# Re-plan of the SBUF overlay: `kcT` and `k_out` move into the K/V region, and a placeholder reservation is dropped

A Trainium2 kernel in raw Bass, reviewed for correctness before it was run.

## The reference

~~~python
import math
import jax, jax.numpy as jnp
from jax import lax
import numpy as np
D_MODEL = 1024
BATCH = 1
SEQ = 128
DEPTH = 2
DEC_BATCH = 1
DEC_SEQ = 512
PAST_LEN = 128
GRID_W = 64
HEAD_DIM = 64
N_HEADS = 8
N_KV_HEADS = 2
GROUP = N_HEADS // N_KV_HEADS
ATTN_W = N_HEADS * HEAD_DIM
KV_W = N_KV_HEADS * HEAD_DIM
WINDOW = 128
BLOCK = 128
HY_W = 512
FILT_EMB = 33
FILT_BANDS = (FILT_EMB - 1) // 2
FILT_HIDDEN = 64
D_FF = 2816
CONV_W = 3
ROPE_BASE = 10000.0
LN_EPS = 1e-5
DEEPNORM_ALPHA = (2 * DEPTH) ** 0.25
DEEPNORM_BETA = (8 * DEPTH) ** -0.25
IN_COLS = ATTN_W + 2 * KV_W + 3 * HY_W + 2 * D_MODEL
SPLITS = [ATTN_W, ATTN_W + KV_W, ATTN_W + 2 * KV_W, ATTN_W + 2 * KV_W + 3 * HY_W,
          ATTN_W + 2 * KV_W + 3 * HY_W + D_MODEL]
kernel_name = 'hybrid_dit_swa_hyena_deepnorm_step'
def layer_norm(x, g, b):
    xf = x.astype(jnp.float32)
    mu = jnp.mean(xf, axis=-1, keepdims=True)
    var = jnp.mean(jnp.square(xf - mu), axis=-1, keepdims=True)
    y = (xf - mu) * lax.rsqrt(var + LN_EPS) * g.astype(jnp.float32) + b.astype(jnp.float32)
    return y.astype(x.dtype)
def centred_dwconv(x, w, b):
    L = x.shape[1]
    xp = jnp.pad(x, ((0, 0), (1, 1), (0, 0)))
    return xp[:, :L] * w[0] + xp[:, 1:L + 1] * w[1] + xp[:, 2:] * w[2] + b
def axial_rope(x):
    L = x.shape[1]
    rows = L // GRID_W
    r, col = jnp.meshgrid(jnp.arange(rows), jnp.arange(GRID_W), indexing='ij')
    pos = jnp.stack([r.reshape(-1), col.reshape(-1)], axis=-1).astype(jnp.float32)
    half = HEAD_DIM // 2
    inv_freq = 1.0 / (ROPE_BASE ** (jnp.arange(0, half, 2, dtype=jnp.float32) / half))
    ang = pos[:, :, None] * inv_freq
    ang = jnp.stack([ang, ang], axis=-2).reshape(L, HEAD_DIM)
    cos = jnp.cos(ang)[None, :, None, :]
    sin = jnp.sin(ang)[None, :, None, :]
    xf = x.astype(jnp.float32)
    xa = xf.reshape(x.shape[:-1] + (2, 2, HEAD_DIM // 4))
    rot = jnp.stack([-xa[..., 1, :], xa[..., 0, :]], axis=-2).reshape(x.shape)
    return (xf * cos + rot * sin).astype(x.dtype)
def softmax_with_sink(logits, sink):
    s = sink[None, :, :, None, None]
    m = jnp.maximum(jnp.max(logits, axis=-1, keepdims=True), s)
    e = jnp.exp(logits - m)
    return e / (jnp.sum(e, axis=-1, keepdims=True) + jnp.exp(s - m))
def context_attention(q, k, v, sink):
    B, Lc = q.shape[:2]
    nb = Lc // BLOCK
    qb = q.reshape(B, nb, BLOCK, N_KV_HEADS, GROUP, HEAD_DIM).transpose(1, 0, 2, 3, 4, 5)
    s_sink = sink.reshape(N_KV_HEADS, GROUP).astype(jnp.float32)
    kf = k.astype(jnp.float32)
    vf = v.astype(jnp.float32)
    scale = HEAD_DIM ** -0.5
    def one_block(qblk):
        logits = jnp.einsum('bqkgd,bskd->bkgqs', qblk.astype(jnp.float32), kf) * scale
        p = softmax_with_sink(logits, s_sink)
        return jnp.einsum('bkgqs,bskd->bqkgd', p, vf)
    out = lax.map(one_block, qb)
    return out.transpose(1, 0, 2, 3, 4, 5).reshape(B, Lc, ATTN_W).astype(q.dtype)
def latent_attention(q, k, v, k_ctx, v_ctx, sink):
    B, L = q.shape[:2]
    Lc = k_ctx.shape[1]
    nb = L // BLOCK
    span = BLOCK + 2 * WINDOW
    qb = q.reshape(B, nb, BLOCK, N_KV_HEADS, GROUP, HEAD_DIM).transpose(1, 0, 2, 3, 4, 5)
    kp = jnp.pad(k.astype(jnp.float32), ((0, 0), (WINDOW, WINDOW), (0, 0), (0, 0)))
    vp = jnp.pad(v.astype(jnp.float32), ((0, 0), (WINDOW, WINDOW), (0, 0), (0, 0)))
    kc = k_ctx.astype(jnp.float32)
    vc = v_ctx.astype(jnp.float32)
    s_sink = sink.reshape(N_KV_HEADS, GROUP).astype(jnp.float32)
    scale = HEAD_DIM ** -0.5
    def one_block(args):
        bi, qblk = args
        start = bi * BLOCK
        kb = lax.dynamic_slice_in_dim(kp, start, span, axis=1)
        vb = lax.dynamic_slice_in_dim(vp, start, span, axis=1)
        qpos = start + jnp.arange(BLOCK)
        kpos = start - WINDOW + jnp.arange(span)
        mask = (jnp.abs(qpos[:, None] - kpos[None, :]) <= WINDOW) & (kpos >= 0)[None, :] & (kpos < L)[None, :]
        qf = qblk.astype(jnp.float32)
        l_ctx = jnp.einsum('bqkgd,bskd->bkgqs', qf, kc) * scale
        l_band = jnp.einsum('bqkgd,bskd->bkgqs', qf, kb) * scale
        l_band = jnp.where(mask[None, None, None], l_band, -jnp.inf)
        p = softmax_with_sink(jnp.concatenate([l_ctx, l_band], axis=-1), s_sink)
        return (jnp.einsum('bkgqs,bskd->bqkgd', p[..., :Lc], vc)
                + jnp.einsum('bkgqs,bskd->bqkgd', p[..., Lc:], vb))
    out = lax.map(one_block, (jnp.arange(nb), qb))
    return out.transpose(1, 0, 2, 3, 4, 5).reshape(B, L, ATTN_W).astype(q.dtype)
def hyena_decay_rates():
    target = 1e-2
    max_decay = math.log(target) / 0.3
    min_decay = math.log(target) / 1.5
    return jnp.abs(jnp.linspace(min_decay, max_decay, HY_W, dtype=jnp.float32))
def hyena_filters(L, lp):
    t = jnp.linspace(0.0, 1.0, L, dtype=jnp.float32)[:, None]
    w = 2.0 * math.pi * jnp.arange(L, dtype=jnp.float32) / L
    f = jnp.linspace(1e-4, FILT_BANDS - 1, FILT_BANDS, dtype=jnp.float32)
    zr = w[:, None] * f[None, :]
    feats = jnp.concatenate([t, jnp.cos(zr), -jnp.sin(zr)], axis=-1)
    h = jnp.sin(lp['filt_freq1'].astype(jnp.float32) * (feats @ lp['filt_w1'].astype(jnp.float32) + lp['filt_b1'].astype(jnp.float32)))
    h = jnp.sin(lp['filt_freq2'].astype(jnp.float32) * (h @ lp['filt_w2'].astype(jnp.float32) + lp['filt_b2'].astype(jnp.float32)))
    h = (h @ lp['filt_w3'].astype(jnp.float32)).reshape(L, 2, HY_W)
    window = jnp.exp(-t * hyena_decay_rates()[None, :])
    return h * window[:, None, :]
def bidir_long_conv(u, h, bias):
    L, C = u.shape[1], u.shape[2]
    g = jnp.concatenate([h[:, 0], jnp.zeros((1, C), jnp.float32), h[:0:-1, 1]], axis=0)
    U = jnp.fft.rfft(u, n=2 * L, axis=1)
    G = jnp.fft.rfft(g, n=2 * L, axis=0)
    y = jnp.fft.irfft(U * G[None], n=2 * L, axis=1)[:, :L]
    return y + u * bias
def hyena_branch(z, lp):
    z = centred_dwconv(z, lp['hy_conv_w'], lp['hy_conv_b'])
    x0, x1, u = jnp.split(z, 3, axis=-1)
    h = hyena_filters(z.shape[1], lp)
    y = bidir_long_conv((x1 * u).astype(jnp.float32), h, lp['hy_bias'].astype(jnp.float32))
    return x0 * y.astype(z.dtype)
def conv_ffn(h, lp):
    gate, val = jnp.split(h @ lp['w_up'], 2, axis=-1)
    gate = centred_dwconv(gate, lp['ffn_conv_w'], lp['ffn_conv_b'])
    return (jax.nn.gelu(gate, approximate=False) * val) @ lp['w_down']
def trunk_layer(x, cond, lp, ctx_k=None, ctx_v=None):
    mod = jax.nn.silu(cond) @ lp['w_ada'] + lp['b_ada']
    sh1, sc1, g1, sh2, sc2, g2 = jnp.split(mod[:, None, :], 6, axis=-1)
    B, L, _ = x.shape
    h = x * (1.0 + sc1) + sh1
    q, k, v, z_hy, gate_a, gate_b = jnp.split(h @ lp['w_in'], SPLITS, axis=-1)
    q = q.reshape(B, L, N_HEADS, HEAD_DIM)
    k = k.reshape(B, L, N_KV_HEADS, HEAD_DIM)
    v = v.reshape(B, L, N_KV_HEADS, HEAD_DIM)
    if ctx_k is None:
        attn = context_attention(q, k, v, lp['attn_sink'])
    else:
        attn = latent_attention(axial_rope(q), axial_rope(k), v, ctx_k, ctx_v, lp['attn_sink'])
    hy = hyena_branch(z_hy, lp)
    merged = jax.nn.sigmoid(gate_a) * (attn @ lp['w_pa']) + jax.nn.sigmoid(gate_b) * (hy @ lp['w_pb'])
    x = layer_norm(DEEPNORM_ALPHA * x + g1 * (merged @ lp['w_out']), lp['ln1_g'], lp['ln1_b'])
    ffn = conv_ffn(x * (1.0 + sc2) + sh2, lp)
    x = layer_norm(DEEPNORM_ALPHA * x + g2 * ffn, lp['ln2_g'], lp['ln2_b'])
    return x, k, v
def setup_inputs(seed: int = 0) -> dict:
    key = jax.random.key(seed)
    ks = jax.random.split(key, 32)
    def nrm(k, shape, scale):
        return jax.random.normal(k, shape, jnp.float32) * scale
    return {
        'x_prompt': nrm(ks[0], (BATCH, SEQ, D_MODEL), 1.0),
        'x_sample': nrm(ks[1], (DEC_BATCH, DEC_SEQ, D_MODEL), 1.0),
        'cache_k': nrm(ks[2], (DEC_BATCH, DEPTH, PAST_LEN, N_KV_HEADS, HEAD_DIM), 1.0),
        'cache_v': nrm(ks[3], (DEC_BATCH, DEPTH, PAST_LEN, N_KV_HEADS, HEAD_DIM), 1.0),
        'c': nrm(ks[4], (DEC_BATCH, D_MODEL), 1.0),
        'c_ctx': nrm(ks[5], (D_MODEL,), 1.0),
        'w_ada': nrm(ks[6], (DEPTH, D_MODEL, 6 * D_MODEL), D_MODEL ** -0.5),
        'b_ada': nrm(ks[7], (DEPTH, 6 * D_MODEL), 0.01),
        'w_in': nrm(ks[8], (DEPTH, D_MODEL, IN_COLS), D_MODEL ** -0.5),
        'attn_sink': nrm(ks[9], (DEPTH, N_HEADS), 1.0),
        'hy_conv_w': nrm(ks[10], (DEPTH, CONV_W, 3 * HY_W), CONV_W ** -0.5),
        'hy_conv_b': nrm(ks[11], (DEPTH, 3 * HY_W), 0.01),
        'filt_w1': nrm(ks[12], (DEPTH, FILT_EMB, FILT_HIDDEN), FILT_EMB ** -0.5),
        'filt_b1': nrm(ks[13], (DEPTH, FILT_HIDDEN), 0.01),
        'filt_freq1': 1.0 + nrm(ks[14], (DEPTH, FILT_HIDDEN), 0.01),
        'filt_w2': nrm(ks[15], (DEPTH, FILT_HIDDEN, FILT_HIDDEN), FILT_HIDDEN ** -0.5),
        'filt_b2': nrm(ks[16], (DEPTH, FILT_HIDDEN), 0.01),
        'filt_freq2': 1.0 + nrm(ks[17], (DEPTH, FILT_HIDDEN), 0.01),
        'filt_w3': nrm(ks[18], (DEPTH, FILT_HIDDEN, 2 * HY_W), FILT_HIDDEN ** -0.5),
        'hy_bias': nrm(ks[19], (DEPTH, HY_W), 1.0),
        'w_pa': nrm(ks[20], (DEPTH, ATTN_W, D_MODEL), ATTN_W ** -0.5),
        'w_pb': nrm(ks[21], (DEPTH, HY_W, D_MODEL), HY_W ** -0.5),
        'w_out': nrm(ks[22], (DEPTH, D_MODEL, D_MODEL), D_MODEL ** -0.5 * DEEPNORM_BETA),
        'ln1_g': 1.0 + nrm(ks[23], (DEPTH, D_MODEL), 0.01),
        'ln1_b': nrm(ks[24], (DEPTH, D_MODEL), 0.01),
        'w_up': nrm(ks[25], (DEPTH, D_MODEL, 2 * D_FF), D_MODEL ** -0.5),
        'ffn_conv_w': nrm(ks[26], (DEPTH, CONV_W, D_FF), CONV_W ** -0.5),
        'ffn_conv_b': nrm(ks[27], (DEPTH, D_FF), 0.01),
        'w_down': nrm(ks[28], (DEPTH, D_FF, D_MODEL), D_FF ** -0.5 * DEEPNORM_BETA),
        'ln2_g': 1.0 + nrm(ks[29], (DEPTH, D_MODEL), 0.01),
        'ln2_b': nrm(ks[30], (DEPTH, D_MODEL), 0.01),
    }
def reference(x_prompt, x_sample, cache_k, cache_v, c, c_ctx, w_ada, b_ada, w_in, attn_sink,
              hy_conv_w, hy_conv_b, filt_w1, filt_b1, filt_freq1, filt_w2, filt_b2, filt_freq2,
              filt_w3, hy_bias, w_pa, w_pb, w_out, ln1_g, ln1_b, w_up, ffn_conv_w, ffn_conv_b,
              w_down, ln2_g, ln2_b):
    y_prompt = x_prompt
    y_sample = x_sample
    keys, values = [], []
    for l in range(DEPTH):
        lp = {
            'w_ada': w_ada[l], 'b_ada': b_ada[l], 'w_in': w_in[l], 'attn_sink': attn_sink[l],
            'hy_conv_w': hy_conv_w[l], 'hy_conv_b': hy_conv_b[l],
            'filt_w1': filt_w1[l], 'filt_b1': filt_b1[l], 'filt_freq1': filt_freq1[l],
            'filt_w2': filt_w2[l], 'filt_b2': filt_b2[l], 'filt_freq2': filt_freq2[l],
            'filt_w3': filt_w3[l], 'hy_bias': hy_bias[l],
            'w_pa': w_pa[l], 'w_pb': w_pb[l], 'w_out': w_out[l], 'ln1_g': ln1_g[l], 'ln1_b': ln1_b[l],
            'w_up': w_up[l], 'ffn_conv_w': ffn_conv_w[l], 'ffn_conv_b': ffn_conv_b[l],
            'w_down': w_down[l], 'ln2_g': ln2_g[l], 'ln2_b': ln2_b[l],
        }
        y_prompt, k_l, v_l = trunk_layer(y_prompt, c_ctx[None, :], lp)
        keys.append(k_l)
        values.append(v_l)
        y_sample, _, _ = trunk_layer(y_sample, c, lp, cache_k[:, l], cache_v[:, l])
    new_cache_k = jnp.stack(keys, axis=1)
    new_cache_v = jnp.stack(values, axis=1)
    return (y_prompt, y_sample, new_cache_k, new_cache_v)
_drawn_inputs = setup_inputs
def setup_inputs(seed=0):
    import zlib
    import numpy as np
    out = dict(_drawn_inputs(seed))
    spreads = {}
    factors = {'cache_k': 8.0,
     'cache_v': 7.622,
     'attn_sink': 8.0,
     'filt_freq1': 6.267,
     'filt_freq2': 3.875,
     'ln1_g': 3.356,
     'ln1_b': 2.882,
     'ffn_conv_b': 8.0,
     'ln2_g': 3.355,
     'ln2_b': 8.323}
    for name, (base, spread) in spreads.items():
        noise = np.random.default_rng([zlib.crc32(name.encode()), seed]).standard_normal(out[name].shape)
        drawn = base * np.exp(spread * noise) if base else spread * noise
        out[name] = __import__('jax').numpy.asarray(drawn.astype(out[name].dtype))
    for name, factor in factors.items():
        out[name] = (out[name] * factor).astype(out[name].dtype)
    return out
~~~

## The kernel before

This version passed the check below.

Parts that the change does not touch are left out, as marked.

~~~python
import math
from contextlib import ExitStack
import numpy as np
import concourse.bass as bass
from concourse import mybir
F32 = mybir.dt.float32
F32R = mybir.dt.float32r
BF16 = mybir.dt.bfloat16
ACT = mybir.ActivationFunctionType
ALU = mybir.AluOpType
P = 128
D_MODEL, DEPTH = 1024, 2
SEQ, DEC_SEQ, PAST = 128, 512, 128
HD, NH, NKV = 64, 8, 2
HY_W, D_FF = 512, 2816
ALPHA = (2 * DEPTH) ** 0.25
LN_EPS = 1e-5
KD = D_MODEL // P
NB = (SEQ + DEC_SEQ) // P
ROW = SEQ + DEC_SEQ + 4
HALF = ROW // 2
C0, L0 = 1, SEQ + 3
CTX, LAT = slice(C0, C0 + SEQ), slice(L0, L0 + DEC_SEQ)
NFF = D_FF // P
FH = NFF // 2
NHY = HY_W // P
CHUNK = 2048
ADA_STEPS = 6 * D_MODEL // 256
ADA_FIRST = 2 * D_MODEL // 256
ADA_GROUP = D_MODEL // 256
DOWN_W = FH * P
F0_BLOCKS, F1_BLOCKS = 14, 16
GEMM = ([("q", 0), ("q", 1), ("k", 0), ("v", 0)] + [("z", i) for i in range(6)]
        + [("F", 1), ("F", 0), ("I", 0), ("F", 1), ("I", 1)]
        + [x for m in range(KD) for x in (("gate", m), ("proj", m))]
        + [("out", i) for i in range(4)]
        + [("up", j) for j in range(FH)] + [("down", m) for m in range(KD)]
        + [("up", FH + j) for j in range(FH)] + [("down", KD + m) for m in range(KD)])
NG = len(GEMM)
WIDTH = {"q": 2048, "k": 1024, "v": 1024, "z": 2048, "gate": 2048, "proj": 1024, "out": 2048,
         "up": 2048, "down": DOWN_W}
WG = [g for g in range(NG) if GEMM[g][0] not in "FI"]
def width(g):
    kind, i = GEMM[g]
    if kind == "F":
        return (F0_BLOCKS, F1_BLOCKS)[i] * P
    return CHUNK if kind == "I" else WIDTH[kind]
def stream():
    order = [(0, "ada", s) for s in range(ADA_FIRST)]
    for layer in range(DEPTH):
        for g in range(NG):
            order.append((layer, "g", g))
            if layer == 0:
                order += [(to, "ada", s) for to, s in ADA_SLOTS.get(g - 1, [])]
    return order
def at_g(kind, i=0, nth=0):
    return [g for g in range(NG) if GEMM[g] == (kind, i)][nth]
ADA_LATER = [(0, s) for s in range(ADA_FIRST, ADA_STEPS)] + [(1, s) for s in range(ADA_STEPS)]
ADA_SLOTS = {}
_due = list(ADA_LATER)
for _m in range(KD):
    _n = 1 + _m % 2
    ADA_SLOTS[at_g("gate", _m)], _due = _due[:_n], _due[_n:]
for _g in ([at_g("up", _j) for _j in range(2, FH)] + [at_g("down", _m) for _m in range(KD)]
           + [at_g("up", _j) for _j in range(FH, 2 * FH)]):
    ADA_SLOTS[_g], _due = _due[:1], _due[1:]
assert not _due and DEPTH == 2
PAR = {}
NPAR = 0
for _name, _n in (("b_ada", 48), ("hy_w", 36), ("hy_b", 12), ("hy_bias", 4), ("ln1_g", 8),
                  ("ln1_b", 8), ("ln2_g", 8), ("ln2_b", 8), ("ff_w", 66), ("ff_b", 22),
                  ("sink", 8), ("cache_k", 128), ("cache_v", 128)):
    PAR[_name] = NPAR
    NPAR += _n
FEAT = 33
NT = 2 * (SEQ + DEC_SEQ)
PAIRS = 5
SH1, SC1, G1, SH2, SC2, G2 = (8 * _i for _i in range(6))
KEYS = [[("own", 0, 1)], [("lat", 0, 2), ("ctx", 0, 1)], [("ctx", 0, 1), ("lat", 0, 3)],
        [("ctx", 0, 1), ("lat", 1, 3)], [("ctx", 0, 1), ("lat", 2, 2)]]
MASK_AT = [0, 2, 0, 0, 0]
TWO_PI_PARTS = (6.28125, 0.0019350051879882812, 3.0199159819120541e-07)
MAGIC = 12582912.0
KV_SPACE = 3 * HY_W
EVENTS = dict(
    params_in=16, trig_in=16, w3_in=16, win_in=16 * 4, mod_done=6, w_hi=NG, w_split=NG,
    h_hi=5 * KD, h_ready=4 * KD, hg_ready=KD, x_scaled=2 * KD,
    qkv_mm=10, qkv_out=10, rot_mm=5, rot_out=5, vt_mm=2, vt_out=4,
    z_mm=12, z_raw=12, z_acc=12, z_out=12, xu_ready=4,
    qk_mm=40, qk_out=40, soft_m=5, exp_out=40,
    pt_mm=40, pt_act=20, pt_dve=20, pv_mm=40, osb_out=5, ot_mm=5, at_hi=5, at_lo=5,
    filt_mm=10, filt_out=10, gs_src=10, gs_hi=10, gs_ready=10, gsp_mm=10, gsp_out=10,
    ut_mm=5, ut_out=5, us_src=4, us_hi=9, us_ready=9, usp_mm=10, usp_out=10,
    y_src=10, y_hi=10, y_ready=10, cinv_mm=1, cinv_out=1, linv_mm=4, hy_src=4, hy_hi=4, hy_ready=4,
    gate_mm=16, gate_out=16, proj_mm=16, proj_out=16, m_src=8, m_hi=8, m_ready=8,
    out_mm=16, out_out=16, up_mm=48, up_raw=24, up_acc=24, up_taps=22, up_gelu=22, up_out=22,
    act_hi=22, act_ready=22, down_mm=32, down_out=32, sq_out=22, sum1_out=16, sum2_out=16,
    mean_mm=4, mean_sq=4, stat_mm=4, ln_var=4, ln_sqrt=4, ln_rstd=4, ln_mid=4 * KD, ln_norm=4 * KD,
    mod_ffn=1, pads_h=3, pads_at=1, kv_dma=32, dve_order=1, act_order=1, pool_order=1,
)
CREDIT = dict(w_split=2, down_mm=2, m_ready=1)
H_FFN, H_NEXT = 2 * KD, 4 * KD
def half(h):
    return slice(HALF * h, HALF * (h + 1))
def groups(h):
    return ((0, C0, C0 + SEQ), (1, L0, HALF)) if h == 0 else ((1, HALF, ROW - 1),)
def out_i(m, h):
    return 2 * m + 1 + h if m < 4 else m + 5 + 4 * h
def down_i(hf, m, h):
    return 16 * hf + (2 * m + 1 + h if hf == 0 or m < 6 else m + 7 + 2 * h)
def sq_i(w, m, h):
    if w == 0:
        return m + 1 + (4 * h if m >= 4 else 0)
    return 12 + m + 1 + (2 * h if m >= 6 else 0)
def sum_i(w, m, h):
    if w == 0:
        return m + (3 * h if m >= 4 else 0)
    return 9 + m + (h if m >= 6 else 0)
class Counts:
    def __init__(self, order):
        self.order = order
        self.layer, self.n = 0, {}
    def start(self, layer):
        self.layer = layer
    def raised(self, event):
        self.n[event] = self.n.get(event, 0) + 1
        return 1
    def slot_of(self, g):
        return (self.layer * NG + g) % 2
    def due(self, event, n):
        return self.layer * EVENTS[event] + CREDIT.get(event, 0) + n
    def prev(self, event, n):
        return (self.layer - 1) * EVENTS[event] + CREDIT.get(event, 0) + n
    def now(self, event):
        return CREDIT.get(event, 0) + self.n[event]
    def end(self):
        for e, n in self.n.items():
            assert e == self.order or n == DEPTH * EVENTS[e], (e, n, EVENTS[e])
def _program(nc, A):
    st = ExitStack()
    sem = {n: st.enter_context(nc.semaphore(n)) for n in EVENTS}
    for n in ("raw0", "raw1", "ada_mm", "row_first", "col_mm", "ada_t",
              "cond_rows_in", "cond_rows", "b_next_in", "cond_in", "x_in", "consts_in", "x_zero",
              "cond_ready", "mod_next", "aff_ffn", "aff_next", "x_norm", "x_tr", "x_row", "mlp_mm", "mlp_arg", "mlp_sin", "mlp_order", "mask_done",
              "y_mm", "y_out", "y_out_act", "y_dma"):
        sem[n] = st.enter_context(nc.semaphore(n))
    def sb(name, shape, dt=F32, where=st):
        return where.enter_context(nc.sbuf_tensor(name, shape, dt))
    x = sb("x", [P, KD, ROW])
    raw = [sb(f"w_raw{i}", [P, CHUNK]) for i in range(2)]
    whi = [sb(f"w_hi{i}", [P, CHUNK], F32R) for i in range(2)]
    wlo = [sb(f"w_lo{i}", [P, CHUNK], F32R) for i in range(2)]
    par = sb("par", [P, -(-NPAR // 16) * 16])
    ident = sb("ident", [P, P])
    rot = sb("rot", [P, P])
    ones = sb("ones", [P, P])
    mask = sb("mask", [P, 5 * P], BF16)
    h2T = sb("h2T", [P, NT])
    cs = sb("cs", [P, KD, 2])
    mod = sb("mod", [P, 48, 2])
    small = sb("small", [P, 128])
    crow = sb("cond_by_row", [P, 2, D_MODEL])
    with ExitStack() as s:
        trig = sb("trig", [P, 2, DEC_SEQ], F32, s)
    with ExitStack() as s:
        prod = sb("prod", [P, 2, HY_W], F32, s)
    with ExitStack() as s:
        hsrc = sb("h_src_rows", [P, 2, ROW], F32, s)
    with ExitStack() as s:
        sb("trig_space", [P, 2 * DEC_SEQ], F32, s)
        sb("mod_rows", [P, 2, P], F32, s)
    gates = sb("gates", [P, 2, ROW])
    with ExitStack() as s:
        rows0 = sb("mod_rows_first", [P, 4 * ADA_GROUP, P], F32, s)
        xin = sb("x_in", [P, NB, D_MODEL], F32, s)
        feat = sb("feat", [FEAT, NT], F32, s)
        mask_in = sb("mask_in", [P, 5 * P], F32, s)
        w1 = sb("w1", [FEAT, P], F32, s)
        w2 = sb("w2", [P, P], F32, s)
        h1T = sb("h1T", [P, NT], F32, s)
    with ExitStack() as s:
        yout = sb("y_rows", [P, NB, D_MODEL], F32, s)
    with ExitStack() as s:
        vhi = sb("v_hi", [P, 10, HY_W], F32R, s)
        vlo = sb("v_lo", [P, 10, HY_W], F32R, s)
    hhi = sb("h_hi", [P, KD, ROW], F32R)
    hlo = sb("h_lo", [P, KD, ROW], F32R)
    with ExitStack() as s:
        with ExitStack() as s2:
            q = sb("q", [P, 4, ROW], F32, s2)
        ath = sb("attn_hi", [P, 4, ROW], F32R, s)
        with ExitStack() as s2:
            k = sb("k", [P, 1, ROW], F32, s2)
            vtok = sb("v_tok", [P, NB, P], F32, s2)
        with ExitStack() as s2:
            send = sb("filter_sums_end", [P, 2, HY_W], F32, s2)
            dreg = sb("d_block", [P, HY_W], F32, s2)
        with ExitStack() as s2:
            us = sb("u_spec", [P, 2, HY_W], F32, s2)
            uctx = sb("u_context", [P, HY_W], F32, s2)
        sb("k_v_space", [P, KV_SPACE], F32, s)
        atl = sb("attn_lo", [P, 4, ROW], F32R, s)
        with ExitStack() as s2:
            mlpv = sb("mlp_vec", [P, 4], F32, s2)
            turns2 = sb("sine_turns", [P, HY_W], F32, s2)
        x0c = sb("x0c", [P, NHY, ROW], F32, s)
        xu = sb("xu", [P, NHY, ROW], F32, s)
        with ExitStack() as s2:
            sc = sb("scores", [P, NH, 4 * P], F32, s2)
            pt = sb("p_t", [P, 2, 4 * P], F32, s2)
            osb = sb("o_sb", [P, 4 * P], F32, s2)
            kcT = sb("kcT", [P, P], F32, s2)
            kout = sb("k_out", [P, P], F32, s2)
            zt = sb("z_rows", [P, 2, ROW], F32, s2)
            ca = sb("z_acc", [P, 2, ROW], F32, s2)
            w3 = sb("w3", [P, 2 * HY_W], F32, s2)
        with ExitStack() as s2:
            hyh = sb("hy_hi", [P, NHY, ROW], F32R, s2)
            hyl = sb("hy_lo", [P, NHY, ROW], F32R, s2)
        with ExitStack() as s2:
            gsp = sb("g_spec", [P, PAIRS, 2, HY_W], F32, s2)
            with ExitStack() as s3:
                filt = sb("filter_blocks", [P, 6, HY_W], F32, s3)
            with ExitStack() as s3:
                ureg = sb("u_blocks", [P, 4, HY_W], F32, s3)
                ufold = sb("u_fold", [P, 4, HY_W], F32, s3)
            yhi = sb("y_hi", [P, 2, 2, HY_W], F32R, s2)
            ylo = sb("y_lo", [P, 2, 2, HY_W], F32R, s2)
    with ExitStack() as s:
        sb("attn_space", [P, 4 * ROW], F32, s)
        with ExitStack() as s2:
            mlb = sb("merged_lo_end", [P, 2, ROW], F32R, s2)
        sb("k_v_space2", [P, KV_SPACE], F32, s)
        with ExitStack() as s2:
            m2_mid = sb("mean_squares", [P, ROW], F32, s2)
        sb("attn_lo_space", [P, 4 * ROW], F32, s)
        mhi = sb("merged_hi", [P, KD, ROW], F32R, s)
        sb("hy_space", [P, 8 * ROW], F32, s)
        mla = sb("merged_lo", [P, KD - 2, ROW], F32R, s)
    with ExitStack() as s:
        sums = sb("sums", [P, 2, ROW], F32, s)
        sq = sb("squares", [P, 2, ROW], F32, s)
        acth = sb("act_hi", [P, FH, ROW], F32R, s)
        actl = sb("act_lo", [P, FH, ROW], F32R, s)
        gz = sb("gate_rows", [P, 2, ROW], F32, s)
        ga = sb("gate_acc", [P, 2, ROW], F32, s)
        with ExitStack() as s2:
            sb("cond_space", [P, 2, D_MODEL], F32, s2)
        m2_last = sb("mean_squares_end", [P, ROW], F32, s)
    ssum = [filt[:, 0, :], filt[:, 1, :], send[:, 0, :], send[:, 1, :]]
    def mlo(d):
        return mla[:, d, :] if d < KD - 2 else mlb[:, d - KD + 2, :]
    gp = st.enter_context(nc.psum_tensor("gemm_psum", [P, 4, 512], F32))
    ax = st.enter_context(nc.psum_tensor("aux_psum", [P, 4, 512], F32))
    def y_banks(b):
        return (gp, ax)[b // 2 % 2][:, 2 * (b % 2):2 * (b % 2) + 2, :]
    def pair(i):
        return gp[:, 2 * (i % 2):2 * (i % 2) + 2, 0:HALF]
    mlp_bank = lambda lay, n: ax[:, (n + 1) % 3, :] if lay else (gp[:, 2, :], gp[:, 3, :], ax[:, 0, :])[n]
    ADA_AT = 384
    def two(row):
        return row.rearrange("p (a b) -> p a b", a=2)
    def tok(b):
        at = C0 if b == 0 else L0 + P * (b - 1)
        return slice(at, at + P)
    AG1, AG2 = small[:, 64:64 + 2 * KD], small[:, 64 + 2 * KD:64 + 4 * KD]
    scf = sc[:, :, :].rearrange("p a b -> p (a b)")
    vrow = scf[:, 0:ROW]
    parc = lambda name, i: par[:, PAR[name] + i:PAR[name] + i + 1]
    cache_k = par[:, PAR["cache_k"]:PAR["cache_k"] + P]
    cache_v = par[:, PAR["cache_v"]:PAR["cache_v"] + P]
    f32 = lambda ap: ap.bitcast(F32)
    TILES, last_read, n_of = [], [], {}
    for g, (kind, i) in enumerate(GEMM):
        for c in range({"F": 0, "I": 0, "k": 1, "v": 1, "down": 1}.get(kind, 2)):
            TILES.append((g, c))
            n = n_of[kind] = n_of.get(kind, 0) + 1
            last_read.append({
                "q": ("qkv_out", n + 4), "k": ("qkv_out", 9), "v": ("qkv_out", 10), "z": ("z_acc", n),
                "gate": ("gate_out", n), "proj": ("proj_out", n), "out": ("out_out", out_i(n - 1, 1)),
                "up": (("up_acc", (n + 1) // 2 + 2), ("up_out", n // 2))[c],
                "down": ("down_out", down_i((n - 1) // KD, (n - 1) % KD, 1))}[kind])
    n_of, chunk_done = {}, []
    for kind, i in GEMM:
        if kind in "FI":
            chunk_done.append(None)
        elif kind in "qkv":
            chunk_done.append(("qkv_mm", {"q": 6 + 2 * i, "k": 9, "v": 10}[kind]))
        elif kind == "out":
            chunk_done.append(("out_mm", out_i(2 * i + 1, 1)))
        elif kind == "up":
            chunk_done.append(("up_mm", 2 * i + 6))
        elif kind == "down":
            chunk_done.append(("down_mm", down_i(i // KD, i % KD, 1)))
        else:
            ev = kind + "_mm"
            n_of[ev] = n_of.get(ev, 0) + 2
            chunk_done.append((ev, n_of[ev]))
    gF = at_g("F", 1)
    STREAM = stream()
    STEP = {item: n for n, item in enumerate(STREAM)}
    chunk_done[gF:gF + 5] = [("gsp_mm", 4), ("cinv_mm", 1), ("linv_mm", 2), ("usp_mm", 10), ("linv_mm", 4)]
    G_V = [(0, 1), (2, 3), (4, 5), (6, 7, 8, 9), (6, 7, 8, 9)]
    U_V = [(0, 0)] + G_V[1:]
    GSP_PAIRS = [3, 4, 0, 1, 2]
    Y_SLOT = [0, 1, 0, 1, 0]
    GS_V = [0, 1, 6, 7, 8, 9, 2, 3, 4, 5]
    US_V = [6, 7, 8, 9, 0, 2, 3, 4, 5]
    key_blocks = [[(kd, f + i) for kd, f, m in ks for i in range(m)] for ks in KEYS]
    mm, tr = nc.tensor.matmul, nc.tensor.transpose
    block = st.enter_context(nc.Block())
    @block.sync
    def _(sp):
        lane = Counts(None)
        due = lane.due
        sp.dma_start(cs[:, :, :], A["cond"]).then_inc(sem["cond_in"], 16)
        for n, (L, what, i) in enumerate(STREAM):
            lane.start(L)
            if n == 2:
                sp.dma_start(ident[:, :], A["ident"]).then_inc(sem["x_in"], 16)
                sp.dma_start(xin[:, 0, :], A["x_prompt"][0]).then_inc(sem["x_in"], 16)
                sp.dma_start(xin[:, 1:NB, :], A["x_sample"][0].rearrange("(b p) d -> p b d", p=P))\
                    .then_inc(sem["x_in"], 16)
                for dst, src in ((feat, "feat"), (w1, "w1"), (w2, "w2"), (mlpv, "mlpv"), (rot, "rot"),
                                 (ones, "ones"), (mask_in, "mask")):
                    sp.dma_start(dst[:, :], A[src]).then_inc(sem["consts_in"], 16)
            if n >= 2:
                before = STREAM[n - 2]
                if before[1] == "ada" and before[0] == 0 and before[2] < ADA_FIRST:
                    sp.wait_ge(sem["ada_mm"], 2 * (before[2] + 1))
                elif before[1] == "ada":
                    sp.wait_ge(sem["ada_t"], 4 * (ADA_LATER.index((before[0], before[2])) + 1))
                else:
                    sp.wait_ge(sem["w_split"], NG * before[0] + CREDIT["w_split"] + before[2] + 1)
            if what == "ada":
                src, w = A["ada"][i] if L == 0 and i < ADA_FIRST else A["ada_t"][L, i], CHUNK
            elif GEMM[i][0] in "FI":
                src, w = A["".join(map(str, GEMM[i]))], width(i)
            else:
                src, w = A["w_" + GEMM[i][0]][L, GEMM[i][1]], width(i)
            sp.dma_start(raw[n % 2][:, 0:w], src).then_inc(sem[f"raw{n % 2}"], 16)
        for b in range(NB):
            sp.wait_ge(sem["y_out"], b + 1)
            sp.wait_ge(sem["y_out_act"], b + 1)
            dst = A["y_prompt"][0] if b == 0 else A["y_sample"][0, P * (b - 1):P * b, :]
            sp.dma_start(dst, yout[:, b, :]).then_inc(sem["y_dma"], 16)
        sp.wait_ge(sem["y_dma"], 16 * NB)
    @block.tensor
    def _(pe):
        pe.sem_inc(sem["down_mm"], CREDIT["down_mm"])
        def ada(t):
            n = STEP[(0, "ada", t // 2)]
            pe.wait_ge(sem[f"raw{n % 2}"], 16 * (n // 2 + 1))
            for kk in range(KD):
                last = mm(gp[0:2, t % 2, ADA_AT:ADA_AT + P], cs[:, kk, :],
                          raw[n % 2][:, P * (KD * (t % 2) + kk):P * (KD * (t % 2) + kk + 1)],
                          start=kk == 0, stop=kk == KD - 1)
            last.then_inc(sem["ada_mm"], 1)
        pe.wait_ge(sem["cond_ready"], 1)
        for t in range(4):
            if t >= 2:
                pe.wait_ge(sem["row_first"], t - 1)
            ada(t)
        pe.wait_ge(sem["x_in"], 16 * 3)
        for d in range(KD):
            if d >= 2:
                pe.wait_ge(sem["x_row"], 2 * (d - 1))
            for b in range(NB):
                o = ax[:, 2 * (d % 2), 0:P] if b == 0 else ax[:, 2 * (d % 2) + 1, P * (b - 1):P * b]
                last = tr(o, xin[:, b, P * d:P * (d + 1)], ident[:, :])
            last.then_inc(sem["x_tr"], 1)
        cols = [(0, 512), (512, 1024), (1024, NT)]
        pe.wait_ge(sem["consts_in"], 16 * 7)
        for n, (a, b) in enumerate(cols):
            if n == 2:
                pe.wait_ge(sem["x_row"], 16)
            mm(mlp_bank(0, n)[:, 0:b - a], w1[:, :], feat[:, a:b], start=True, stop=True).then_inc(sem["mlp_mm"], 1)
            for t in range(4 + 2 * n, 6 + 2 * n):
                pe.wait_ge(sem["row_first"], t - 1)
                ada(t)
        for t in range(10, 4 * ADA_GROUP):
            pe.wait_ge(sem["row_first"], t - 1)
            ada(t)
        for t in range(4 * ADA_GROUP):
            pe.wait_ge(sem["row_first"], t + 1)
            tr(ax[:, 3, 2 * t:2 * t + 2], rows0[0:2, t, :], ident[0:2, 0:2]).then_inc(sem["col_mm"], 1)
        for n, (a, b) in enumerate(cols):
            pe.wait_ge(sem["mlp_sin"], n + 1)
            mm(mlp_bank(1, n)[:, 0:b - a], w2[:, :], h1T[:, a:b], start=True, stop=True).then_inc(sem["mlp_mm"], 1)
        lane = Counts(None)
        due, raised, now, slot_of = lane.due, lane.raised, lane.now, lane.slot_of
        def tile(g, c, blocks, off, moving, event, ready=None):
            t = TILES.index((g, c))
            if t >= 2:
                ev, n = last_read[t - 2]
                pe.wait_ge(sem[ev], due(ev, n))
            s = slot_of(g)
            for kk in range(blocks):
                if ready:
                    ready(kk)
                for n, (w, lo) in enumerate(((whi[s], False), (whi[s], True), (wlo[s], False))):
                    for hf in range(2):
                        last = mm(gp[:, 2 * (t % 2) + hf, 0:HALF],
                                  w[:, off + P * kk:off + P * (kk + 1)],
                                  moving(kk, lo)[:, hf * HALF:(hf + 1) * HALF],
                                  start=kk == 0 and n == 0, stop=kk == blocks - 1 and n == 2)
            last.then_inc(sem[event], raised(event))
        def tile_half(g, c, blocks, off, moving, event, hf, ready=None):
            t, s = TILES.index((g, c)), slot_of(g)
            for kk in range(blocks):
                if ready:
                    ready(kk)
                for n, (w, lo) in enumerate(((whi[s], False), (whi[s], True), (wlo[s], False))):
                    last = mm(gp[:, 2 * (t % 2) + hf, 0:HALF],
                              w[:, off + P * kk:off + P * (kk + 1)], moving(kk, lo)[:, half(hf)],
                              start=kk == 0 and n == 0, stop=kk == blocks - 1 and n == 2)
            last.then_inc(sem[event], raised(event))
        def tile_both(g, c, blocks, off, moving, event, ready=None):
            t = TILES.index((g, c))
            if t >= 2:
                ev, n = last_read[t - 2]
                pe.wait_ge(sem[ev], due(ev, n))
            s = slot_of(g)
            for kk in range(blocks):
                if ready:
                    ready(kk)
                for n, (w, lo) in enumerate(((whi[s], False), (whi[s], True), (wlo[s], False))):
                    for hf in range(2):
                        last = mm(gp[:, 2 * (t % 2) + hf, 0:HALF],
                                  w[:, off + P * kk:off + P * (kk + 1)], moving(kk, lo)[:, half(hf)],
                                  start=kk == 0 and n == 0, stop=kk == blocks - 1 and n == 2)
                        if kk == blocks - 1 and n == 2:
                            last.then_inc(sem[event], raised(event))
        def opening(g0, event, banks, free, base, between):
            for hf in range(2):
                for p_ in range(2):
                    g = g0 + p_
                    s = slot_of(g)
                    if hf == 0:
                        pe.wait_ge(sem["w_split"], due("w_split", g + 1))
                    free(hf, p_)
                    for kk in range(KD):
                        if p_ == 0:
                            pe.wait_ge(sem["h_ready"], due("h_ready", base + KD * hf + kk + 1))
                        for c in range(2):
                            for n, (w, lo) in enumerate(((whi[s], False), (whi[s], True), (wlo[s], False))):
                                last = mm(banks(c, p_, hf), w[:, P * (KD * c + kk):P * (KD * c + kk + 1)],
                                          (hlo if lo else hhi)[:, kk, half(hf)],
# ... lines 449 to 476 left out
        def qk(b, n0, n1):
            for n in range(n0, n1):
# ... lines 479 to 486 left out
                for kd, f, m in KEYS[b]:
                    rhs = {"own": lambda: k[pr, 0, CTX], "ctx": lambda: kcT[pr, :],
                           "lat": lambda: k[pr, 0, L0 + P * f:L0 + P * (f + m)]}[kd]()
                    last = mm(ax[:, n % 4, at:at + P * m], q[pr, j, tok(b)], rhs, start=True, stop=True)
# ... lines 491 to 723 left out
    def _(act):
# ... lines 725 to 781 left out
        def mean_square(w, h):
            act.wait_ge(sem["mean_mm"], due("mean_mm", 2 * w + h + 1))
            run((m2_mid, m2_last)[w][:, half(h)], ax[:, h, 0:HALF], ACT.Square, scale=1 / D_MODEL)\
                .then_inc(sem["mean_sq"], raised("mean_sq"))
        def root_rows(w, h):
# ... lines 787 to 814 left out
        for L in range(DEPTH):
# ... lines 816 to 852 left out
            for i in range(6):
# ... lines 854 to 867 left out
                if i == 0:
# ... lines 869 to 871 left out
                    run(vtok[:, 0, :], ax[:, 2, 0:P], ACT.Copy).then_inc(sem["vt_out"], raised("vt_out"))
                    run(kcT[:, :], ax[:, 2, P:2 * P], ACT.Copy).then_inc(sem["vt_out"], raised("vt_out"))
                    run(kout[:, :], ax[:, 2, 2 * P:3 * P], ACT.Copy).then_inc(sem["vt_out"], raised("vt_out"))
                if i:
                    tpv(i - 1)
# ... lines 877 to 1046 left out
    def _(dve):
        lane = Counts("dve_order")
        due, raised, now, slot_of = lane.due, lane.raised, lane.now, lane.slot_of
        V = nc.vector
        TT, TS, STT = V.tensor_tensor, V.tensor_scalar, V.scalar_tensor_tensor
# ... lines 1052 to 1086 left out
        def ada_t(to, c):
# ... lines 1088 to 1090 left out
            for t in (2 * c, 2 * c + 1):
                for gr in range(2):
# ... lines 1093 to 1097 left out
                    V.tensor_tensor_reduce(out=ax[:, 2 * gr:2 * gr + 2, :].rearrange("p a b -> p (a b)"),
                                           in0=raw[n % 2][:, D_MODEL * (t % 2):D_MODEL * (t % 2 + 1)],
                                           in1=crow[:, gr, :], scale=1.0, scalar=0.0, op0=ALU.mult,
                                           op1=ALU.add, accum_out=dst).then_inc(sem["ada_t"], 1)
# ... lines 1102 to 1217 left out
        def sum2(w, m, h=None):
# ... lines 1219 to 1222 left out
            if m == 1:
                STT(sums[:, 1, cols_], sums[:, 1, cols_], LN_EPS * D_MODEL / P, sq[:, 1, cols_], ALU.add, ALU.add)\
                    .then_inc(sem["sum2_out"], raised("sum2_out"))
            else:
                TT(sums[:, 1, cols_], sums[:, 1, cols_], sq[:, m % 2, cols_], ALU.add).then_inc(sem["sum2_out"], raised("sum2_out"))
        def ln_rstd(w, h):
            dve.wait_ge(sem["stat_mm"], due("stat_mm", 2 * w + h + 1))
            dve.wait_ge(sem["mean_sq"], due("mean_sq", 2 * w + h + 1))
            r = ax[:, 2 + h, 0:HALF]
            STT(r, r, 1 / D_MODEL, (m2_mid, m2_last)[w][:, half(h)], ALU.mult, ALU.subtract)\
                .then_inc(sem["dve_order"], raised("dve_order"))
            dve.wait_ge(sem["dve_order"], now("dve_order"))
# ... lines 1235 to 1239 left out
        def centre(w, h, d):
            STT(x[:, d, half(h)], ax[:, h, 0:HALF], -1 / D_MODEL, x[:, d, half(h)], ALU.mult, ALU.add)\
                .then_inc(sem["ln_mid"], raised("ln_mid"))
        def ln_mul(w, h, d):
# ... lines 1244 to 1502 left out
    def _(pool):
        lane = Counts("pool_order")
        due, raised, now, slot_of = lane.due, lane.raised, lane.now, lane.slot_of
        G = nc.gpsimd
# ... lines 1507 to 1532 left out
        for L in range(DEPTH):
# ... lines 1534 to 1547 left out
            pool.wait_ge(sem["vt_out"], due("vt_out", 4))
            pool.dma_start(A["out_k"][L], kout[:, :]).then_inc(sem["kv_dma"], 16)
            pool.dma_start(A["out_v"][L], vtok[:, 0, :]).then_inc(sem["kv_dma"], 16)
            pool.wait_ge(sem["kv_dma"], 32 * (L + 1))
# ... lines 1552 to 1607 left out
def _dft_constants():
# ... lines 1609 to 1615 left out
    N, NC = 2 * DEC_SEQ, 2 * SEQ
# ... lines 1617 to 1649 left out
def _shape_constants():
# ... lines 1651 to 1660 left out
    pos = np.stack([np.repeat(np.arange(DEC_SEQ // 64), 64), np.tile(np.arange(64), DEC_SEQ // 64)])
    ang = pos.astype(np.float32)[:, None, :] * inv.astype(np.float32)[None, :, None]
    ang = np.tile(np.concatenate([ang, ang], axis=1).reshape(HD, DEC_SEQ), (2, 1))
# ... lines 1664 to 1688 left out
def _layouts(i):
    out = {}
    D = DEPTH
# ... lines 1692 to 1697 left out
    heads = [g * 4 + j for j in range(4) for g in range(2)]
    qw = qw.reshape(D, D_MODEL, NH, HD)[:, :, heads].reshape(D, D_MODEL, 512)
    out["w_q"] = chunks(qw, 2)
    out["w_k"], out["w_v"] = chunks(rest[..., 0:P], 1), chunks(rest[..., P:2 * P], 1)
    z = rest[..., 2 * P:2 * P + 3 * HY_W].reshape(D, D_MODEL, 12, P)
    order = [t for n in range(4) for t in (4 + n, 8 + n)] + [0, 1, 2, 3]
    out["w_z"] = chunks(z[:, :, order].reshape(D, D_MODEL, 12 * P), 2)
    ga = rest[..., 2 * P + 3 * HY_W:].reshape(D, D_MODEL, 2, KD, P)
    out["w_gate"] = chunks(ga.transpose(0, 1, 3, 2, 4).reshape(D, D_MODEL, 16 * P), 2)
    pa = np.asarray(i["w_pa"]).reshape(D, NH, HD, D_MODEL)[:, heads].reshape(D, 512, D_MODEL)
    out["w_proj"] = chunks(np.concatenate([pa, np.asarray(i["w_pb"])], axis=1), 1)
    out["w_out"] = chunks(np.asarray(i["w_out"]), 2)
    up = np.asarray(i["w_up"]).reshape(D, D_MODEL, 2, NFF, P).transpose(0, 1, 3, 2, 4)
    out["w_up"] = chunks(up.reshape(D, D_MODEL, 2 * D_FF), 2)
    down = np.asarray(i["w_down"]).reshape(D, 2, D_FF // 2, D_MODEL)
    out["w_down"] = np.ascontiguousarray(np.concatenate([chunks(down[:, 0], 1), chunks(down[:, 1], 1)], axis=1))
    w_ada = np.asarray(i["w_ada"])
    out["ada"] = chunks(w_ada[:1, :, :2 * D_MODEL], 2)[0]
    w_t = w_ada.transpose(0, 2, 1).reshape(D, ADA_STEPS, 2, P, D_MODEL)
    out["ada_t"] = np.ascontiguousarray(w_t.transpose(0, 1, 3, 2, 4)).reshape(D, ADA_STEPS, P, CHUNK)
    col = lambda v: np.asarray(v).reshape(D, -1, P).transpose(0, 2, 1)
# ... lines 1719 to 1726 left out
    c2 = np.stack([np.asarray(i["c_ctx"]), np.asarray(i["c"])[0]], axis=-1)
    out["cond_rows"] = np.ascontiguousarray(np.broadcast_to(c2.T, (P, 2, D_MODEL)))
    out["cond"] = np.ascontiguousarray(c2.reshape(KD, P, 2).transpose(1, 0, 2))
    hid = np.asarray(i["filt_w2"]).shape[1]
# ... lines 1731 to 1741 left out
def kernel(**inputs):
    import concourse.bacc as bacc
    from concourse.bass_utils import run_bass_kernel_spmd
    nc = bacc.Bacc("TRN2", target_bir_lowering=False, num_devices=1, dynamic_dma_scratch_size=4096)
    arrays = {**_layouts(inputs), **_shape_constants()}
    A = {n: nc.dram_tensor("in_" + n, a.shape, mybir.dt.from_np(a.dtype), kind="ExternalInput").ap()
         for n, a in arrays.items()}
    outs = {"y_prompt": (1, SEQ, D_MODEL), "y_sample": (1, DEC_SEQ, D_MODEL),
            "out_k": (DEPTH, SEQ, NKV * HD), "out_v": (DEPTH, SEQ, NKV * HD)}
    for n, s in outs.items():
        A[n] = nc.dram_tensor("res_" + n, s, F32, kind="ExternalOutput").ap()
# ... lines 1753 to 1757 left out
~~~

## The change

The change lowers the kernel's peak SBUF use per partition. The transposed cached keys `kcT` and the output staging tile `kout` leave the crowded scores scope and join `k` and `vtok` in the region reserved by `k_v_space`, since all four live over the same span of attention. The conditioning rows already have a permanent home in `crow`, so the unused `cond_space` reservation in the feed-forward scope is removed. No instruction, wait or semaphore count changes.

~~~diff
--- before.py
+++ after.py
@@ -191,8 +191,10 @@
         ath = sb("attn_hi", [P, 4, ROW], F32R, s)
         with ExitStack() as s2:
             k = sb("k", [P, 1, ROW], F32, s2)
             vtok = sb("v_tok", [P, NB, P], F32, s2)
+            kcT = sb("kcT", [P, P], F32, s2)
+            kout = sb("k_out", [P, P], F32, s2)
         with ExitStack() as s2:
             send = sb("filter_sums_end", [P, 2, HY_W], F32, s2)
             dreg = sb("d_block", [P, HY_W], F32, s2)
         with ExitStack() as s2:
@@ -208,10 +210,8 @@
         with ExitStack() as s2:
             sc = sb("scores", [P, NH, 4 * P], F32, s2)
             pt = sb("p_t", [P, 2, 4 * P], F32, s2)
             osb = sb("o_sb", [P, 4 * P], F32, s2)
-            kcT = sb("kcT", [P, P], F32, s2)
-            kout = sb("k_out", [P, P], F32, s2)
             zt = sb("z_rows", [P, 2, ROW], F32, s2)
             ca = sb("z_acc", [P, 2, ROW], F32, s2)
             w3 = sb("w3", [P, 2 * HY_W], F32, s2)
         with ExitStack() as s2:
@@ -243,10 +243,8 @@
         acth = sb("act_hi", [P, FH, ROW], F32R, s)
         actl = sb("act_lo", [P, FH, ROW], F32R, s)
         gz = sb("gate_rows", [P, 2, ROW], F32, s)
         ga = sb("gate_acc", [P, 2, ROW], F32, s)
-        with ExitStack() as s2:
-            sb("cond_space", [P, 2, D_MODEL], F32, s2)
         m2_last = sb("mean_squares_end", [P, ROW], F32, s)
     ssum = [filt[:, 0, :], filt[:, 1, :], send[:, 0, :], send[:, 1, :]]
     def mlo(d):
         return mla[:, d, :] if d < KD - 2 else mlb[:, d - KD + 2, :]
~~~

## The check

The check is the build for the chip, then a run in the instruction-level simulator with its race detector on. The run must end, and the outputs must be finite and agree with the reference within bounds. The ways it can end:

A. it passes
B. a data race: two accesses to the same memory (SBUF, PSUM or DRAM) that nothing orders, a PSUM bank conflict among them
C. a semaphore race: a wait that different increments can meet, or an increment or clear that is not ordered with a wait and can change what the wait sees
D. deadlock or hang: instructions wait on each other for ever, whether the build finds the cycle, the simulator stops, or the run times out
E. NaN or inf turns up in an output or on the way
F. wrong values: finite, but they differ from the reference by more than the check allows
G. a read of memory that was never written or still holds another tile's data, or an access out of bounds
H. the build refuses the kernel: no space, an operand or instruction that the hardware rules do not allow, or a check of the builder such as low-precision accumulation
I. the chip stops the program with an error

## The review, before the run

Only addresses change, so semaphore counts against `EVENTS` are as before. The risk lies in which buffers now share bytes, and in whether the old waits order the new pairs. Sizes below are float32 per partition, with `ROW = 128 + 512 + 4 = 644`.

**Peak space.** Measured from `ath`, the first scope shrinks from 21328 to 21072. The feed-forward scope loses its 21368 peak and ends at 19964. `cond_space` was allocated and released with no handle kept, and `m2_last` keeps its address. Space is safe.

**Shifted buffers.** Measured from the start of `sc`:
- `zt` moves from [5888,7176) to [5632,6920).
- `ca` moves from [7176,8464) to [6920,8208).
- `w3` moves from [8464,9488) to [8208,9232).
- `filt` is [5120,8192), so `w3`, which feeds the filter matmuls, still clears it by 16 floats.
- `ca` and `zt` overlapped `filt` before and still do. The last z tile uses slot 1 of `zt` and touches filter blocks 2 and 3 in both versions.
- `w3` stays beyond `m2_last`, which ends at 8124, so a layer-1 load cannot hit it. Its overlap with `mla` grows from chunk 5 to chunks 4 and 5; all of `mla` is read by the out GEMM. This looks safe.

**`kcT` in the K/V region.** It now lies under `dreg` and `uctx` ([1024,1536) of the region). `vtok` blocks 3 and 4 already overlapped those, and PV for the last query block reads them after the last `qk` has read `kcT`. Whatever protected `vtok` protects `kcT`.

**`kout` in the K/V region: least trusted.** The region is `sb("k_v_space", [P, KV_SPACE], F32, s)` with `KV_SPACE = 3 * HY_W = 1536`. The inner scope now holds:
- `k`: 644, at [0,644)
- `vtok`: 5 × 128 = 640, at [644,1284)
- `kcT`: 128, at [1284,1412)
- `kout`: 128, at [1412,1540)

The total is 1540, four floats over. The inner scope is released before the placeholder is allocated, so no allocator error follows. `atl` starts at 1536. Thus `kout[:, 124:128]` is the same 16 bytes as `atl[:, 0, 0:4]`: pad column 0 and context tokens 0 to 2. Rounding allocations up to a larger alignment would only widen the overlap.

The users of those bytes in each layer now include:
- ACT writes them with `run(kout[:, :], ax[:, 2, 2 * P:3 * P], ACT.Copy)`.
- A DMA reads them with `pool.dma_start(A["out_k"][L], kout[:, :])`.
- The step that zeroes the attention pads (`pads_at`) writes column 0.
- The low-part step for context block 0 (`at_lo`) writes columns 1 to 3.
- The projection matmuls read all of it.

ACT's write comes before `at_lo` if the latter waits on `at_hi`. The DMA read is the problem. Its only visible waiter is Pool: `pool.wait_ge(sem["kv_dma"], 32 * (L + 1))`. The attention output is in PSUM and Pool cannot read PSUM, so DVE or ACT probably makes the low part. That engine needs a chain from Pool's wait, for example through a later weight split or z result. At i = 1, `tpv(0)` comes early, and Pool may have split the first two z chunks before waiting on `vt_out`. The old `kout` address was next reused by the much later filter blocks, so block 0 had no reason to wait on this DMA.

The pad memset is a second suspect. If it comes before the `vt_out` wait, nothing visible orders it against ACT's copy. If it comes after the `kv_dma` wait, it is ordered.

**Values.** In ordinary timing the small DMA should finish long before block 0's output is stored. Tokens 0 to 2 are rewritten after the copy, and a nonzero pad in column 0 should stay in a pad column. Wrong numbers or NaN are therefore less likely than a detector report. A hidden chain through Pool is the main route to a pass.

**Other classes.** No wait or increment changed, so deadlock and semaphore races are unlikely. Operand shapes and dtypes are untouched.

A 34%, B 53%, C 1%, D 1%, E 1%, F 6%, G 2%, H 1%, I 1%.

Forecast: B

## The result

The version failed with a data race.

~~~text
RaceCondition: Single-core race (core 0)
WRITE(k_out) without proper synchronization with prior op WRITE(attn_lo) which is Pool instruction #32, but this WRITE is only synchronized with Pool instructions through #26.
Prior Instruction I-19668 :  PL Memset out=[dt.float32@attn_lo_set:[[2576, 128], [644, 4]]] mode=Const constant=0  update:S[pool_order]++1
Current Instruction I-14438 : ACT Activation out=[dt.float32@k_out_set:[[128, 128], [1, 128]]] in=[dt.float32@aux_psum_set+1280:[[2048, 128], [1, 128]], 0, 1, 0] func=ActivationFunctionType.Copy  update:S[vt_out]++1
~~~

## The repair

A later version passed the same check. Against the failing version:

~~~diff
--- before.py
+++ after.py
@@ -75,19 +75,19 @@
 FEAT = 33
 NT = 2 * (SEQ + DEC_SEQ)
 PAIRS = 5
 SH1, SC1, G1, SH2, SC2, G2 = (8 * _i for _i in range(6))
 KEYS = [[("own", 0, 1)], [("lat", 0, 2), ("ctx", 0, 1)], [("ctx", 0, 1), ("lat", 0, 3)],
         [("ctx", 0, 1), ("lat", 1, 3)], [("ctx", 0, 1), ("lat", 2, 2)]]
 MASK_AT = [0, 2, 0, 0, 0]
 TWO_PI_PARTS = (6.28125, 0.0019350051879882812, 3.0199159819120541e-07)
 MAGIC = 12582912.0
-KV_SPACE = 3 * HY_W
+KV_SPACE = 3 * HY_W + 16
 EVENTS = dict(
     params_in=16, trig_in=16, w3_in=16, win_in=16 * 4, mod_done=6, w_hi=NG, w_split=NG,
     h_hi=5 * KD, h_ready=4 * KD, hg_ready=KD, x_scaled=2 * KD,
     qkv_mm=10, qkv_out=10, rot_mm=5, rot_out=5, vt_mm=2, vt_out=4,
     z_mm=12, z_raw=12, z_acc=12, z_out=12, xu_ready=4,
     qk_mm=40, qk_out=40, soft_m=5, exp_out=40,
     pt_mm=40, pt_act=20, pt_dve=20, pv_mm=40, osb_out=5, ot_mm=5, at_hi=5, at_lo=5,
     filt_mm=10, filt_out=10, gs_src=10, gs_hi=10, gs_ready=10, gsp_mm=10, gsp_out=10,
     ut_mm=5, ut_out=5, us_src=4, us_hi=9, us_ready=9, usp_mm=10, usp_out=10,
~~~

## Why

**The cause.** The change puts two more 128-wide tiles into the inner scope that holds `k` and `vtok`:

- `kcT = sb("kcT", [P, P], F32, s2)`
- `kout = sb("k_out", [P, P], F32, s2)`

That scope is released before the outer scope reserves its place with `sb("k_v_space", [P, KV_SPACE], F32, s)`. The reservation is `3 * HY_W = 1536` floats per partition. The inner tiles need 644 + 640 + 128 + 128 = 1540. Nothing compares the two figures, so allocation succeeds and `atl` (`attn_lo`) starts at 1536, inside the last four floats of `kout`. `kout[:, 124:128]` and `atl[:, 0, 0:4]` are then the same bytes. This assumes packed allocations. Any alignment padding after the 644-float `k` would widen the overlap.

**The message.** The prior operation is a Pool Memset with output `[[2576, 128], [644, 4]]` on `attn_lo`. It writes one element at the start of each of the four rows, so it zeroes pad column 0. Only row 0 meets `kout`, in a single element per partition (`kout[:, 124]` with packed allocations).

The current operation is the ACT copy of `[128, 128]` that updates `vt_out`, which is `run(kout[:, :], ax[:, 2, 2 * P:3 * P], ACT.Copy)`. ACT had synchronised with Pool only through instruction #26, and the memset is #32. Two engines write the same bytes with nothing between them. Before the change `kout` lay in the scores scope, away from `atl`, so this copy needed no wait for that memset.

In this run the memset came first and the copy second. The copy would therefore leave a K value in row 0's pad column.

**The repair.** One line matters: `KV_SPACE = 3 * HY_W + 16`. The reservation becomes 1552 floats and the contents still take 1540, so `atl` begins past the end of `kout`. The 12 spare floats also cover modest alignment padding.

This is a cure. The two tensors no longer share bytes, so no ordering is needed, and no wait was added. It also removes the other overlapping pairs, among them the stores to `atl` columns 1 to 3 against the copy, and against the DMA that reads `kout`.

`k_v_space2` uses the same constant, so the tensors behind it in the merged scope shift by the same 16 floats. `kcT` and `kout` stay in their new home and `cond_space` stays removed. Those parts therefore passed, and dropping `cond_space` has nothing to do with the fault. Moving `kcT` alone would end at 1412 and fit (not run).

**Not settled.**
- The layer of the reported pair.
- The exact alignment of the allocations.
- Whether the DMA read of `kout` would have raced with the low-part stores. The tool reported one pair only.
- Whether any output value was wrong in the failing version.

## On a chip

Yes, harm is possible. The Trainium skill's page "Trainium Architecture — The Big Picture" says the engines run in parallel and that unsynchronised access to the same memory is a real hazard. From the code and the message, and with packed allocations, a memset landing between the ACT copy and the DMA would put zeros in column 124 of `out_k`; in the other order a K value stays in a pad column, and nothing shown says whether that reaches an output.

## The review in hindsight

The forecast B was right. The deciding step was to add up the inner scope and compare it with `KV_SPACE`: "The total is 1540, four floats over." It also saw that the allocator would not object and named the shared bytes.

Its first suspect was not the pair reported, though the report of one pair does not settle whether the DMA pair was ordered. It called the DMA read "the problem" and the pad memset only "a second suspect". The tool reported the memset against ACT's copy, the very case the review described as "nothing visible orders it against ACT's copy". The memset's code is left out above, so the order could not be read there.

One real gap is that the review checked the filter-scope overlap only for `kcT`. At [1412,1540) `kout` also lies under `dreg` and `uctx` at [1024,1536), and the argument from `vtok` readers says nothing of the `kout` DMA. The repaired version keeps that overlap and passes, so the check found no fault in it.

## What to carry to other kernels

When an overlay is built from a scope that is released and then re-reserved by a placeholder of fixed size, add up the contents, alignment padding included, and compare the sum with the placeholder whenever a tile is moved in. The allocator will not report an overflow, because the inner tiles are already gone. Then list every writer and reader of the neighbour that now shares bytes, pad memsets and DMAs included: code that ran safely at separate addresses has no reason to carry a wait between them.
